# Moving the residual accumulation to GpSimd and peeling the first trip of the top-k-to-expert transition on DVE and PE

A Trainium2 kernel in raw Bass, reviewed for correctness before it was run.

## The reference

~~~python
import math
import jax, jax.numpy as jnp
from jax import lax
import numpy as np
D_MODEL = 2048
BATCH = 1
SEQ = 256
DEPTH = 1
CHUNK = 64
Q_BLOCK = 128
POOL_WINDOWS = (2, 4, 8, 16)
POOL_GROUPS = 4
POOL_WIDTH = D_MODEL // 2
POOL_GROUP_DIM = POOL_WIDTH // POOL_GROUPS
N_HEADS = 8
HEAD_DIM = D_MODEL // 32
V_DIM = 2 * HEAD_DIM
QK_WIDTH = N_HEADS * 2 * HEAD_DIM
ATTN_WIDTH = N_HEADS * V_DIM
N_BRANCHES = 2
IN_COLS = POOL_WIDTH + 2 * QK_WIDTH + ATTN_WIDTH + N_BRANCHES * D_MODEL
NUM_BUCKETS = 32
MAX_DISTANCE = 128
PEER_HEADS = 8
N_KEYS = 128
N_EXPERTS = N_KEYS * N_KEYS
PEER_KEY_DIM = 256
PEER_HALF = PEER_KEY_DIM // 2
PEER_TOPK = 16
PEER_TOKEN_BLOCK = 128
PLE_DIM = 256
ALPHA = (2 * DEPTH) ** 0.25
BETA = (8 * DEPTH) ** -0.25
LN_EPS = 1e-5
MASK_VALUE = -1e30
kernel_name = "hybrid_pool_diffattn_peer_deepnorm"
def layer_norm(x, g, b):
    xf = x.astype(jnp.float32)
    mu = jnp.mean(xf, axis=-1, keepdims=True)
    var = jnp.mean(jnp.square(xf - mu), axis=-1, keepdims=True)
    y = (xf - mu) * lax.rsqrt(var + LN_EPS) * g.astype(jnp.float32) + b.astype(jnp.float32)
    return y.astype(x.dtype)
def rms_norm(x, g):
    xf = x.astype(jnp.float32)
    y = xf * lax.rsqrt(jnp.mean(jnp.square(xf), axis=-1, keepdims=True) + LN_EPS)
    return (y * g.astype(jnp.float32)).astype(x.dtype)
def t5_bucket(rel):
    nb = NUM_BUCKETS // 2
    ret = (rel > 0).astype(jnp.int32) * nb
    n = jnp.abs(rel)
    max_exact = nb // 2
    is_small = n < max_exact
    nf = jnp.maximum(n, 1).astype(jnp.float32)
    large = max_exact + (jnp.log(nf / max_exact) / math.log(MAX_DISTANCE / max_exact)
                         * (nb - max_exact)).astype(jnp.int32)
    large = jnp.minimum(large, nb - 1)
    return ret + jnp.where(is_small, n, large)
def causal_pool_mixer(xp, w_grp, scale):
    B, S, _ = xp.shape
    xf = xp.astype(jnp.float32)
    cs = jnp.pad(jnp.cumsum(xf, axis=1), ((0, 0), (1, 0), (0, 0)))
    t = jnp.arange(S)
    means = []
    for gi, w in enumerate(POOL_WINDOWS):
        lo, hi = gi * POOL_GROUP_DIM, (gi + 1) * POOL_GROUP_DIM
        start = jnp.maximum(t + 1 - w, 0)
        win = jnp.take(cs[..., lo:hi], t + 1, axis=1) - jnp.take(cs[..., lo:hi], start, axis=1)
        cnt = (t + 1 - start).astype(jnp.float32)
        means.append(win / cnt[None, :, None])
    mixed = (jnp.concatenate(means, axis=-1) - xf).astype(xp.dtype)
    grp = mixed.reshape(B, S, POOL_GROUPS, POOL_GROUP_DIM)
    y = jnp.einsum('bsgc,gcd->bsgd', grp, w_grp).reshape(B, S, POOL_WIDTH)
    return y * scale
def diff_attention(q1, q2, k1, k2, v, lam, bias_table):
    B, S = q1.shape[0], q1.shape[1]
    nblk = S // Q_BLOCK
    scale = HEAD_DIM ** -0.5
    kpos = jnp.arange(S)
    kchunk = kpos // CHUNK
    def to_blocks(q):
        return q.reshape(B, nblk, Q_BLOCK, N_HEADS, HEAD_DIM).transpose(1, 0, 2, 3, 4)
    def one_block(args):
        qa, qb, bi = args
        qpos = bi * Q_BLOCK + jnp.arange(Q_BLOCK)
        rel = kpos[None, :] - qpos[:, None]
        bias = jnp.transpose(bias_table[t5_bucket(rel)].astype(jnp.float32), (2, 0, 1))
        mask = kchunk[None, :] <= (qpos // CHUNK)[:, None]
        def probs(q, k):
            s = jnp.einsum('bqhd,bkhd->bhqk', q, k).astype(jnp.float32) * scale + bias
            s = jnp.where(mask, s, MASK_VALUE)
            return jax.nn.softmax(s, axis=-1)
        a = probs(qa, k1) - lam * probs(qb, k2)
        return jnp.einsum('bhqk,bkhe->bqhe', a.astype(v.dtype), v)
    out = lax.map(one_block, (to_blocks(q1), to_blocks(q2), jnp.arange(nblk)))
    return out.transpose(1, 0, 2, 3, 4).reshape(B, S, N_HEADS, V_DIM)
def peer_layer(x, wq, keys1, keys2, u_tab, v_tab):
    B, S, D = x.shape
    q = jnp.einsum('bsd,de->bse', x, wq).reshape(B, S, PEER_HEADS, 2, PEER_HALF)
    s1 = jnp.einsum('bshc,kc->bshk', q[..., 0, :], keys1).astype(jnp.float32)
    s2 = jnp.einsum('bshc,kc->bshk', q[..., 1, :], keys2).astype(jnp.float32)
    v1, i1 = lax.top_k(s1, PEER_TOPK)
    v2, i2 = lax.top_k(s2, PEER_TOPK)
    cand = (v1[..., :, None] + v2[..., None, :]).reshape(B, S, PEER_HEADS, PEER_TOPK * PEER_TOPK)
    cidx = (i1[..., :, None] * N_KEYS + i2[..., None, :]).reshape(B, S, PEER_HEADS, PEER_TOPK * PEER_TOPK)
    vals, pos = lax.top_k(cand, PEER_TOPK)
    ids = jnp.take_along_axis(cidx, pos, axis=-1)
    gates = jax.nn.softmax(vals, axis=-1)
    T = B * S
    nb = T // PEER_TOKEN_BLOCK
    xt = x.reshape(nb, PEER_TOKEN_BLOCK, D)
    ids_t = ids.reshape(nb, PEER_TOKEN_BLOCK, PEER_HEADS * PEER_TOPK)
    g_t = gates.reshape(nb, PEER_TOKEN_BLOCK, PEER_HEADS * PEER_TOPK)
    def one_block(args):
        xb, ib, gb = args
        ug = jnp.take(u_tab, ib, axis=0)
        vg = jnp.take(v_tab, ib, axis=0)
        h = jnp.einsum('td,tkd->tk', xb, ug)
        a = (jax.nn.gelu(h.astype(jnp.float32), approximate=False) * gb).astype(xb.dtype)
        return jnp.einsum('tk,tkd->td', a, vg)
    out = lax.map(one_block, (xt, ids_t, g_t))
    return out.reshape(B, S, D)
def setup_inputs(seed: int = 0) -> dict:
    key = jax.random.key(seed)
    ks = jax.random.split(key, 32)
    f32 = jnp.float32
    nrm = lambda k, shape, s: jax.random.normal(k, shape, f32) * s
    L, D = DEPTH, D_MODEL
    return {
        "x": nrm(ks[0], (BATCH, SEQ, D), 1.0),
        "p": nrm(ks[1], (DEPTH, BATCH, SEQ, PLE_DIM), 1.0),
        "ln_in_g": 1.0 + nrm(ks[2], (D,), 0.02),
        "ln_in_b": nrm(ks[3], (D,), 0.02),
        "w_in": nrm(ks[4], (L, D, IN_COLS), D ** -0.5),
        "pool_grp_w": nrm(ks[5], (L, POOL_GROUPS, POOL_GROUP_DIM, POOL_GROUP_DIM), POOL_GROUP_DIM ** -0.5),
        "pool_scale": 1.0 + nrm(ks[6], (L, POOL_WIDTH), 0.1),
        "lambda_q1": nrm(ks[7], (L, HEAD_DIM), 0.1),
        "lambda_k1": nrm(ks[8], (L, HEAD_DIM), 0.1),
        "lambda_q2": nrm(ks[9], (L, HEAD_DIM), 0.1),
        "lambda_k2": nrm(ks[10], (L, HEAD_DIM), 0.1),
        "subln_g": 1.0 + nrm(ks[11], (L, V_DIM), 0.02),
        "w_branch_pool": nrm(ks[12], (L, POOL_WIDTH, D), POOL_WIDTH ** -0.5 * BETA),
        "w_branch_attn": nrm(ks[13], (L, ATTN_WIDTH, D), ATTN_WIDTH ** -0.5 * BETA),
        "gate_b": nrm(ks[14], (L, N_BRANCHES, D), 0.1),
        "w_out": nrm(ks[15], (L, D, D), D ** -0.5 * BETA),
        "ln1_g": 1.0 + nrm(ks[16], (L, D), 0.02),
        "ln1_b": nrm(ks[17], (L, D), 0.02),
        "peer_wq": nrm(ks[18], (L, D, PEER_HEADS * PEER_KEY_DIM), D ** -0.5),
        "peer_keys1": nrm(ks[19], (L, N_KEYS, PEER_HALF), PEER_HALF ** -0.5),
        "peer_keys2": nrm(ks[20], (L, N_KEYS, PEER_HALF), PEER_HALF ** -0.5),
        "peer_u": nrm(ks[21], (L, N_EXPERTS, D), D ** -0.5),
        "peer_v": nrm(ks[22], (L, N_EXPERTS, D), BETA),
        "ple_w": nrm(ks[23], (L, PLE_DIM, D), PLE_DIM ** -0.5 * BETA),
        "ple_gate_w": nrm(ks[24], (L, D, D), D ** -0.5),
        "ln2_g": 1.0 + nrm(ks[25], (L, D), 0.02),
        "ln2_b": nrm(ks[26], (L, D), 0.02),
        "rel_bias": nrm(ks[27], (NUM_BUCKETS, N_HEADS), 0.5),
    }
def reference(x, p, ln_in_g, ln_in_b, w_in, pool_grp_w, pool_scale,
              lambda_q1, lambda_k1, lambda_q2, lambda_k2, subln_g,
              w_branch_pool, w_branch_attn, gate_b, w_out, ln1_g, ln1_b,
              peer_wq, peer_keys1, peer_keys2, peer_u, peer_v,
              ple_w, ple_gate_w, ln2_g, ln2_b, rel_bias):
    B, S, D = x.shape
    c0 = POOL_WIDTH
    c1 = c0 + QK_WIDTH
    c2 = c1 + QK_WIDTH
    c3 = c2 + ATTN_WIDTH
    x = layer_norm(x, ln_in_g, ln_in_b)
    for i in range(DEPTH):
        h = jnp.einsum('bsd,de->bse', x, w_in[i])
        xp = h[..., :c0]
        q = h[..., c0:c1].reshape(B, S, N_HEADS, 2, HEAD_DIM)
        k = h[..., c1:c2].reshape(B, S, N_HEADS, 2, HEAD_DIM)
        v = h[..., c2:c3].reshape(B, S, N_HEADS, V_DIM)
        g_pre = h[..., c3:].reshape(B, S, N_BRANCHES, D)
        yp = causal_pool_mixer(xp, pool_grp_w[i], pool_scale[i])
        lam_init = 0.8 - 0.6 * math.exp(-0.3 * i)
        lam = (jnp.exp(jnp.sum(lambda_q1[i].astype(jnp.float32) * lambda_k1[i].astype(jnp.float32)))
               - jnp.exp(jnp.sum(lambda_q2[i].astype(jnp.float32) * lambda_k2[i].astype(jnp.float32)))
               + lam_init)
        att = diff_attention(q[..., 0, :], q[..., 1, :], k[..., 0, :], k[..., 1, :], v, lam, rel_bias)
        att = rms_norm(att, subln_g[i]) * (1.0 - lam_init)
        ya = att.reshape(B, S, ATTN_WIDTH)
        gates = jax.nn.sigmoid(g_pre + gate_b[i])
        merged = (gates[..., 0, :] * jnp.einsum('bsc,cd->bsd', yp, w_branch_pool[i])
                  + gates[..., 1, :] * jnp.einsum('bsc,cd->bsd', ya, w_branch_attn[i]))
        y = jnp.einsum('bsd,de->bse', merged, w_out[i])
        x = layer_norm(ALPHA * x + y, ln1_g[i], ln1_b[i])
        f = peer_layer(x, peer_wq[i], peer_keys1[i], peer_keys2[i], peer_u[i], peer_v[i])
        e = jax.nn.sigmoid(jnp.einsum('bsd,de->bse', x, ple_gate_w[i])) * jnp.einsum('bsc,cd->bsd', p[i], ple_w[i])
        x = layer_norm(ALPHA * x + f + e, ln2_g[i], ln2_b[i])
    return x
_drawn_inputs = setup_inputs
def setup_inputs(seed=0):
    import zlib
    import numpy as np
    out = dict(_drawn_inputs(seed))
    spreads = {}
    factors = {'lambda_k1': 187.576,
     'lambda_q2': 5.488,
     'lambda_k2': 8.0,
     'subln_g': 4.167,
     'ln2_g': 20.352,
     'ln2_b': 21.593,
     'lambda_q1': 27.642}
    for name, (base, spread) in spreads.items():
        noise = np.random.default_rng([zlib.crc32(name.encode()), seed]).standard_normal(out[name].shape)
        drawn = base * np.exp(spread * noise) if base else spread * noise
        out[name] = __import__('jax').numpy.asarray(drawn.astype(out[name].dtype))
    for name, factor in factors.items():
        out[name] = (out[name] * factor).astype(out[name].dtype)
    return out
~~~

## The kernel before

This version passed the check below.

Parts that the change does not touch are left out, as marked.

~~~python
import math
from contextlib import ExitStack
import numpy as np
import concourse.bass as bass
from concourse import mybir
F32 = mybir.dt.float32
F32R = mybir.dt.float32r
BF16 = mybir.dt.bfloat16
U32 = mybir.dt.uint32
ALU = mybir.AluOpType
ACT = mybir.ActivationFunctionType
AX = mybir.AxisListType
P = 128
D = 2048
S = 256
NT = S // P
KD = D // P
HEADS = 8
HD = 64
EPS = 1e-5
DEPTH = 1
ALPHA = (2 * DEPTH) ** 0.25
LAM_INIT = 0.8 - 0.6 * math.exp(-0.3 * 0)
SCALE = HD ** -0.5
MASK = -1e30
LOWEST = -3.0e38
NK = 128
TOPK = 16
BUCKETS = 32
MAX_DISTANCE = 128
REL = 512
WINDOWS = (2, 4, 8, 16)
UNIT = 1024
PHASES = [("v", 8), ("qk", 16), ("pool", 8), ("gate", 32), ("grp", 1), ("branch", 16), ("wout", 16),
          ("plew", 2), ("wq", 16), ("pleg", 16), ("u", 128), ("vtab", 128)]
BASE = {}
# ... lines 37 to 40 left out
UNITS = 2 * _c
ACT_LEAD = 3
DVE_LEAD = 1
TOPK_CHUNKS = 64
FIRST_ONES = 104
# ... lines 46 to 76 left out
def hybrid_block_kernel(nc, a, out):
    with ExitStack() as ctx:
        def sem(name):
            return ctx.enter_context(nc.semaphore(name))
# ... lines 81 to 88 left out
        XH = nxt("x_t_hi", [P, KD, S], F32R)
        XL = nxt("x_t_lo", [P, KD, S], F32R)
        RAW = nxt("raw", [P, 4, UNIT])
        HI = nxt("w_hi", [P, 4, UNIT], F32R)
        LO = nxt("w_lo", [P, 2, UNIT], F32R)
        IOTA = nxt("iota", [P, P], BF16)
        I1T = nxt("i1_t", [P, S], BF16)
        I2T = nxt("i2_t", [P, S])
        GATET = nxt("gate_t", [P, S])
        OH = at("onehots", [P, 2, 2, 2, P], word[0])
        oh_end = word[0] + 2 * 2 * 2 * P
        IDENT = nxt("ident", [P, P])
        GB = nxt("gate_b", [P, 32])
        PSC = nxt("pool_scale", [P, 8])
        SUBG = nxt("subln_g", [P, 1])
        INVC = nxt("window_fill", [P, 4, 16])
        NM = nxt("neg_max", [P, 4])
        SM = nxt("exp_sum", [P, 4])
        RC = nxt("exp_recip", [P, 4])
        SSQ = nxt("att_ssq", [P, NT, HEADS])
        SSD = nxt("att_std", [P, NT, HEADS])
        SSR = nxt("att_rstd", [P, NT, HEADS])
        SST = nxt("att_newton", [P, NT, HEADS])
        word[0] = max(word[0], oh_end)
        STATS = nxt("bn", [P, NT, 4, 6])
        MV = nxt("mean_var", [P, NT, 2])
        VE = nxt("var_eps", [P, NT])
        STD = nxt("std", [P, NT])
        RS = nxt("rstd", [P, NT])
        RT = nxt("newton", [P, NT])
        LAM = nxt("lam", [P, 4])
        PAD = nxt("pad", [P, 1])
        GSUM = nxt("gate_sum", [P, 16])
        assert word[0] <= 20440, word[0]
        B0 = 20440
        BUF = at("experts", [P, NK, S], B0)
        QK = at("q_k_t", [P, 2, HEADS, S], B0)
        YAH = at("ya_hi", [P, 8, S], B0, F32R)
        YAL = at("ya_lo", [P, 8, S], B0 + 2048, F32R)
        VT = at("v_t", [P, HEADS, S], B0 + 8320 + 4096)
        V = at("v", [P, NT, 1024], B0 + 4096)
        PEMB = at("p_t", [P, 2, S], B0 + 4096)
        XP = at("pool_in", [P, 8, 16 + S], B0 + 6144)
        QH = at("peer_q", [P, 2, S], B0 + 6144)
        KEYS = at("keys_t", [P, 2, NK], B0 + 6656)
        GT = at("gates_t", [P, 32, S], B0 + 8320)
        LNG = at("ln_gb", [P, 2, D], B0 + 8320)
        PW = at("p_w", [P, NT, D], B0 + 8320 + 4096)
        SIG = at("ple_gate", [P, NT, D], B0 + 8320)
        X0 = at("x0", [P, NT, D], B0 + 16512)
        MH = at("yp_hi", [P, 8, S], B0 + 20608, F32R)
        ML = at("yp_lo", [P, 8, S], B0 + 22656, F32R)
        AH = at("a_hi", [P, 2, S], B0 + 24704, F32R)
        AL = at("a_lo", [P, 2, S], B0 + 25216, F32R)
        BIAS = at("bias", [P, 384], B0 + 25728)
        S0 = at("s_tile0", [P, 2, P], B0 + 26496)
        S1 = at("s_tile1", [P, 2, S], B0 + 26752)
        PT = at("p_t_att", [P, 3, P], B0 + 27264)
        QS = at("q_k_head", [P, 2, S], B0 + 27648)
        ATT = at("att", [P, NT * HEADS, P], B0 + 28160)
        LAMW = at("lam_w", [P, 4, HD], B0 + 30720)
        POOL = at("pool_w", [P, 2, 2, 16 + S], B0 + 30976)
        TBL = at("rel_table", [P, 8], B0 + 32104)
        OHC = at("bucket_onehot", [P, REL], B0 + 28160)
        BR = at("bias_by_rel", [P, REL], B0 + 28672)
        K0 = B0 + FIRST_ONES * S
        RES = at("picks", [P, 3, 2 * HEADS, TOPK], K0)
        S12 = at("tk_s", [P, 2, NK], K0 + 768)
        V16 = at("tk_v", [P, 2, TOPK], K0 + 1024)
        IU = at("tk_iu", [P, 2, TOPK], K0 + 1056, U32)
        IF = at("tk_if", [P, 2, TOPK], K0 + 1088)
        POS = at("tk_pos", [P, TOPK], K0 + 1120, U32)
        AB = at("tk_ab", [P, 2, TOPK], K0 + 1136, U32)
        ABF = at("tk_abf", [P, 2, TOPK], K0 + 1168)
        CAND = at("tk_cand", [P, TOPK, TOPK], K0 + 1200)
        EQ = at("tk_eq", [P, 2, TOPK, TOPK], K0 + 1456)
        PICKS = at("picks_by_tile", [P, 3, NT, P], K0 + 1200)
        SC = at("scores", [P, 2 * HEADS, 2, NK], B0 + 28672)
        TV = at("tk_top", [P, TOPK], K0 + 1968)
        RES2 = at("residual", [P, NT, D], B0)
        LNG2 = at("ln2_gb", [P, 2, D], B0 + 4096)
        PS = ctx.enter_context(nc.psum_tensor("ps", [P, 8, 512], F32))
        bias_dram = nc.dram_tensor("bias_by_rel_dram", [HEADS, P, REL], F32, kind="Internal").ap()
        spill = nc.dram_tensor("residual_dram", [NT, P, D], F32, kind="Internal").ap()
# ... lines 173 to 219 left out
        ypl_ready = sem("ypl_ready")
        sig_ready = sem("sig_ready")
        merged_ready = sem("merged_ready")
        ah_ready = sem("ah_ready")
        al_ready = sem("al_ready")
        n_act = sem("n_act")
        n_dve = sem("n_dve")
        peer_scores = sem("peer_scores")
        peer_sb = sem("peer_sb")
        acc_ready = sem("acc_ready")
        spill_out = sem("spill_out")
        res_in = sem("res_in")
        ones_ready = sem("ones_ready")
        tk_done = sem("tk_done")
        ge_in = sem("ge_in")
        ge_exp = sem("ge_exp")
        picks_ready = sem("picks_ready")
        picks_t = sem("picks_t_done")
        picks_sb = sem("picks_sb")
# ... lines 239 to 244 left out
        block = ctx.enter_context(nc.Block())
        def val(i, per, k):
            return k if i is None else i * per + k
        def n_units(name):
# ... lines 249 to 252 left out
        def _(sp):
            for tt in range(NT):
                sp.dma_start(X0[:, tt, :], a["x"][tt * P:(tt + 1) * P, :]).then_inc(x_in[tt], 16)
            for n in range(2):
                sp.dma_start(LNG[:, n, :], bass.AP(tensor=a["ln_in"].tensor, offset=n * D, ap=[[0, P], [1, D]])
                             ).then_inc(ln_in[0], 16)
            def load(i, per, u, src):
                if u >= 4 or i is not None:
                    sp.wait_ge(lo_ready, val(i, per, u - 3))
                sp.dma_start(RAW[:, u % 4, :], src).then_inc(raw_in[u % 4], 16)
            blocks = {"v": 24, "qk": 8, "pool": 0, "gate": 32}
            def src(name, i, c, half):
                cols = slice(half * UNIT, (half + 1) * UNIT)
                k = val(i, 2, c)
# ... lines 267 to 271 left out
            for name, n in PHASES:
# ... lines 273 to 286 left out
                with sp.Fori(first, n // 2) as i:
                    for j in range(4):
                        load(i, 4, b + j, src(name, i, j // 2, j % 2))
            sp.wait_ge(spill_out, 32)
            for tt in range(NT):
                for half in range(2):
                    cols = slice(half * (D // 2), (half + 1) * (D // 2))
                    sp.wait_ge(out_ready, 2 * tt + half + 1)
                    sp.dma_start(out[0, tt * P:(tt + 1) * P, cols], RES2[:, tt, cols]).then_inc(out_done, 16)
            sp.wait_ge(out_done, 16 * 2 * NT)
        @block.gpsimd
        def _(pool):
            count = [0]
            def step(ins):
                count[0] += 1
                ins.then_inc(pool_self, 1)
# ... lines 303 to 314 left out
            nc.gpsimd.iota(IOTA[:, :], pattern=[[1, P]], base=0, channel_multiplier=0,
                           allow_small_or_imprecise_dtypes=True).then_inc(const_ready, 1)
            nc.gpsimd.memset(XP[:, :, 0:16], 0.0).then_inc(const_ready, 1)
            pool.wait_ge(rel_sb, 1)
            pool.dma_start(bias_dram, BR[0:HEADS, :].unsqueeze(1).to_broadcast([HEADS, P, REL])).then_inc(rel_out, 16)
# ... lines 320 to 331 left out
            with pool.Fori(1, HEADS) as i:
                bias(i)
            pool.wait_ge(yal_ready, 4)
            for k in range(2):
                pool.dma_start(PEMB[:, k, :], a["p_t"][k]).then_inc(keys_in, 16)
            for k in range(2):
                pool.dma_start(KEYS[:, k, :], a["keys_t"][k]).then_inc(keys_in, 16)
            pool.wait_ge(al_ready, KD)
            pool.wait_ge(ah_ready, KD)
            for n in range(2):
                pool.dma_start(LNG[:, n, :], bass.AP(tensor=a["ln1"].tensor, offset=n * D, ap=[[0, P], [1, D]])
                               ).then_inc(ln_in[1], 16)
            for tt in range(NT):
                pool.wait_ge(acc_ready, tt + 1)
                pool.dma_start(spill[tt], X0[:, tt, :]).then_inc(spill_out, 16)
            pool.wait_ge(spill_out, 32)
            nc.gpsimd.memset(BUF[:, TOPK_CHUNKS:FIRST_ONES, :], 1.0).then_inc(ones_ready, 1)
            pool.wait_ge(picks_sb, 1)
            nc.gpsimd.memset(BUF[:, FIRST_ONES:NK, :], 1.0).then_inc(ones_ready, 1)
            pool.wait_ge(al_ready, KD + 2 + KD + 36)
            for piece in range(16):
                n, q = piece // 4, piece % 4
                pool.wait_ge(ah_ready, KD + 2 + KD + 36 + 5 * piece)
# ... lines 355 to 362 left out
        def _(act):
            ch = Chain(act, act_self)
            def conv(i, per, u):
                act.wait_ge(raw_in[u % 4], 16 * val(i, per // 4, u // 4 + 1))
                if u >= 4 or i is not None:
                    act.wait_ge(unit_done, val(i, per, u - 3))
                nc.scalar.activation(HI[:, u % 4, :], RAW[:, u % 4, :], ACT.Copy).then_inc(hi_ready, 1)
            def run(name, iters, per, slots, pre=None, start=0, stop=None, cper=0, handler_first=None):
                b = BASE[name]
                def body(i, off):
# ... lines 373 to 389 left out
            def xt_hi(n, keep):
                for g in range(8):
                    act.wait_ge(xt_done, 8 * n + g + 1)
                    ps = PS[:, g, :].rearrange("p (k t) -> p k t", k=2)
                    if keep:
                        nc.scalar.activation(GT[:, 2 * g:2 * g + 2, :], ps, ACT.Copy)
                    nc.scalar.activation(XH[:, 2 * g:2 * g + 2, :], ps, ACT.Copy).then_inc(xh_ready, 1)
            for u in range(ACT_LEAD):
                conv(None, 4, u)
# ... lines 399 to 404 left out
            def vbody(i, off):
                for j in range(4):
                    conv(i, 4, 2 * off + j + ACT_LEAD)
                    if j % 2:
                        c = j // 2
                        act.wait_ge(unit_done, val(i, 4, BASE["v"] + 2 * c + 2))
                        nc.scalar.activation(VT[:, bass.ds(val(i, 2, c), 1), :], PS[:, 2 * c, 0:S], ACT.Copy) \
                            .then_inc(act_evac, 1)
            vbody(None, 0)
            with act.Fori(1, 4) as i:
                vbody(i, 0)
            def block_out(name, q0, dst, per):
                def make(q):
                    def slot(i, off):
                        act.wait_ge(unit_done, val(i, 2 * per, BASE[name] + 2 * q + 2))
                        nc.scalar.activation(dst(i, q), PS[:, 2 * (q % 2), 0:S], ACT.Copy).then_inc(act_evac, 1)
                    return slot
                return make
# ... lines 423 to 472 left out
            act.wait_ge(small_in, 80)
            act.wait_ge(unit_done, BASE["grp"] + 2)
            for m in range(8):
                nc.scalar.activation(MH[:, m, :], PS[:, m // 2, (m % 2) * S:(m % 2 + 1) * S], ACT.Copy,
# ... lines 477 to 489 left out
            def stage(name, done, src, ah):
                b = BASE[name]
                def pre(i, c):
                    act.wait_ge(unit_done, val(i, 4, b + 2 * c - 2))
                    nc.scalar.activation(ah[:, c % 2, :], src(i, c), ACT.Copy).then_inc(ah_ready, 1)
                return pre
# ... lines 496 to 501 left out
            std_of(2)
            act.wait_ge(unit_done, BASE["plew"] + 4)
            for tt in range(NT):
                for q in range(4):
                    nc.scalar.activation(PW[:, tt, q * 512:(q + 1) * 512], nbank(tt, q), ACT.Copy).then_inc(n_act, 1)
            act.wait_ge(x_ready, 8)
            xt_hi(1, True)
            def score_out(i, head):
                act.wait_ge(peer_scores, head + 1 if i is None else i)
                nc.scalar.activation(SC[:, bass.ds(2 * head if i is None else i * 2 - 2, 2), :, :]
                                     .rearrange("p j f k -> p (j f k)"), PS[:, 4, :], ACT.Copy).then_inc(peer_sb, 1)
            def wq_body(i):
                for j in range(4):
                    conv(i, 4, BASE["wq"] + j + ACT_LEAD)
                    if j % 2:
                        c = j // 2
                        act.wait_ge(unit_done, val(i, 4, BASE["wq"] + 2 * c + 2))
                        nc.scalar.activation(QH[:, c, :], PS[:, 2 * c, 0:S], ACT.Copy).then_inc(act_evac, 1)
                    if j == 1 and i is not None:
                        score_out(i, None)
            wq_body(None)
            with act.Fori(1, HEADS) as i:
                wq_body(i)
            score_out(None, HEADS - 1)
            def x1_t(i, c):
                return GT[:, bass.ds(i * 2 + c, 1), :].rearrange("p a t -> p (a t)")
            run("pleg", 8, 4, {}, pre=stage("pleg", KD + 2, x1_t, AH))
            act.wait_ge(unit_done, BASE["u"])
            for tt in range(NT):
                for q in range(4):
                    nc.scalar.activation(SIG[:, tt, q * 512:(q + 1) * 512], nbank(tt, q), ACT.Sigmoid) \
                        .then_inc(n_act, 1)
            def gelu_a(c):
                def slot(i, off):
                    act.wait_ge(unit_done, val(i, 8, BASE["u"] + 2 * c + 2))
                    nc.scalar.activation(BUF[:, bass.ds(i * 4 + c, 1), :].rearrange("p a t -> p (a t)"),
                                         PS[:, 2 * (c % 2), 0:S], ACT.Gelu).then_inc(act_evac, 1)
                return slot
            act.wait_ge(acc_ready, NT)
            nc.scalar.preload_act_table(ACT.Gelu)
            run("u", 16, 8, {1: gelu_a(0), 3: gelu_a(1), 5: gelu_a(2), 7: gelu_a(3)})
            act.wait_ge(ge_in, 1)
            nc.scalar.activation(RES[:, 2, :, :], RES[:, 2, :, :], ACT.Exp).then_inc(ge_exp, 1)
            nc.scalar.preload_act_table(ACT.Gelu)
            def gelu_b(i):
                for j in range(4):
                    conv(i, 4, BASE["u"] + 2 * TOPK_CHUNKS + j + ACT_LEAD)
                    if j % 2:
                        act.wait_ge(unit_done, val(i, 4, BASE["u"] + 2 * TOPK_CHUNKS + j + 1))
                        ps = PS[:, 2 * (j // 2), 0:S]
                        nc.scalar.activation(ps, ps, ACT.Gelu).then_inc(gelu_ready, 1)
            with act.Fori(0, 32) as i:
                gelu_b(i)
            done = KD + 2 + KD
            def vt_body(i, last):
                for c in range(2):
                    act.wait_ge(unit_done, val(i, 4, BASE["vtab"] + 2 * c - 2 + (252 if last else 0)))
                    k = 126 + c if last else i * 2 + c
                    nc.scalar.activation(XH[:, c, :], BUF[:, bass.ds(k, 1), :].rearrange("p a t -> p (a t)"),
                                         ACT.Copy).then_inc(ah_ready, 1)
                    for j in range(2):
                        u = BASE["vtab"] + 2 * c + j + ACT_LEAD + (252 if last else 0)
                        if u < UNITS or not last:
                            conv(i, 4, u)
            act.wait_ge(g_used, 64)
            act.wait_ge(dve_evac, 80)
            act.wait_ge(unit_done, BASE["vtab"])
            with act.Fori(0, 63) as i:
                vt_body(i, False)
# ... lines 571 to 573 left out
        def _(dve):
            ch = Chain(dve, dve_self)
            v = nc.vector
            def conv(i, per, u):
                dve.wait_ge(hi_ready, val(i, per, u + 1))
                if u >= 2 or i is not None:
                    dve.wait_ge(unit_done, val(i, per, u - 1))
                v.tensor_tensor(LO[:, u % 2, :], RAW[:, u % 4, :], HI[:, u % 4, :].bitcast(F32), ALU.subtract) \
                    .then_inc(lo_ready, 1)
            def newton(dst, x, std, tmp, factor=1.0):
                ch.link(v.reciprocal(dst, std))
                ch.link(v.tensor_tensor(tmp, dst, dst, ALU.mult))
# ... lines 586 to 593 left out
            def centre(x, g, tt):
                ch.tag(v.scalar_tensor_tensor(out=x[:, tt, :], in0=x[:, tt, :], scalar=MV[:, tt, 0:1],
                                              in1=g[:, 0, :], op0=ALU.subtract, op1=ALU.mult))
            def rescale(x, g, tt, half, signal):
                h = slice(half * (D // 2), (half + 1) * (D // 2))
                v.scalar_tensor_tensor(out=x[:, tt, h], in0=x[:, tt, h], scalar=RS[:, tt:tt + 1],
                                       in1=g[:, 1, h], op0=ALU.mult, op1=ALU.add).then_inc(signal, 1)
            def variance():
                v.tensor_scalar(VE[:, :], MV[:, :, 1], EPS, None, ALU.add).then_inc(var_ready, 1)
            def finish_norm(n):
                dve.wait_ge(std_ready, n)
# ... lines 605 to 706 left out
            dve.wait_ge(att_sb, HEADS)
            v.tensor_scalar(SST[:, :, :], SSQ[:, :, :], 1.0 / P, EPS, ALU.mult, ALU.add).then_inc(att_ms, 1)
            dve.wait_ge(att_sd, 1)
            fl = lambda t: t[:, :, :].rearrange("p a b -> p (a b)")
# ... lines 711 to 720 left out
            for m in range(8):
                dve.wait_ge(yph_ready, 2 * (m // 2) + 2)
                v.scalar_tensor_tensor(out=ML[:, m, :], in0=PS[:, m // 2, (m % 2) * S:(m % 2 + 1) * S],
                                       scalar=PSC[:, m:m + 1], in1=MH[:, m, :].bitcast(F32),
                                       op0=ALU.mult, op1=ALU.subtract).then_inc(ypl_ready, 1)
            for b in range(4):
                dve.wait_ge(yah_ready, b + 1)
                v.scalar_tensor_tensor(out=YAL[:, 2 * b:2 * b + 2, :],
                                       in0=PS[:, 4 + b, :].rearrange("p (h t) -> p h t", h=2),
                                       scalar=SUBG[:, 0:1], in1=YAH[:, 2 * b:2 * b + 2, :].bitcast(F32),
                                       op0=ALU.mult, op1=ALU.subtract).then_inc(yal_ready, 1)
            def merge(c):
                def slot(i):
                    dve.wait_ge(unit_done, val(i, 4, BASE["branch"] + 2 * c + 2))
                    dve.wait_ge(sig_ready, i * 2 + c + 1)
                    g = [GT[:, bass.ds(i * 2 + (c + 16 * br), 1), :].rearrange("p a t -> p (a t)")
                         for br in range(2)]
                    ch.tag(v.tensor_tensor(g[0], PS[:, 2 * c, 0:S], g[0], ALU.mult))
                    v.tensor_tensor(g[1], PS[:, 2 * c, S:2 * S], g[1], ALU.mult).then_inc(dve_evac, 1)
                    ch.wait()
                    dve.wait_ge(dve_evac, i * 2 + c + 1)
                    v.tensor_tensor(g[0], g[0], g[1], ALU.add).then_inc(merged_ready, 1)
                return slot
            run("branch", 8, 4, {1: merge(0), 3: merge(1)}, cper=2)
            def stage(name, done, src, ah, al):
                def pre(i, c):
                    dve.wait_ge(ah_ready, val(i, 2, done + c + 1))
                    v.tensor_tensor(al[:, c % 2, :], src(i, c), ah[:, c % 2, :].bitcast(F32), ALU.subtract) \
                        .then_inc(al_ready, 1)
# ... lines 750 to 755 left out
            for half in range(2):
                dve.wait_ge(unit_done, BASE["plew"] - 1 + half)
                for tt, q in ((tt, 2 * half + q) for tt in range(NT) for q in range(2)):
                    x = X0[:, tt, q * 512:(q + 1) * 512]
                    v.scalar_tensor_tensor(out=x, in0=x, scalar=ALPHA, in1=nbank(tt, q), op0=ALU.mult,
                                           op1=ALU.add).then_inc(n_dve, 1)
            for j in range(4):
                conv(None, 4, BASE["plew"] + j + DVE_LEAD)
# ... lines 764 to 770 left out
                    variance()
                    dve.wait_ge(ln_in[1], 32)
                    for tt in range(NT):
                        centre(X0, LNG, tt)
            ch.wait()
            finish_norm(2)
            xt_lo(1)
            run("wq", 8, 4, {})
            run("pleg", 8, 4, {}, pre=stage("pleg", KD + 2, gt_block, AH, AL))
            for tt in range(NT):
                dve.wait_ge(n_act, 8 + 4 * (tt + 1))
                ch.link(v.tensor_tensor(SIG[:, tt, :], SIG[:, tt, :], PW[:, tt, :], ALU.mult))
                v.scalar_tensor_tensor(out=X0[:, tt, :], in0=X0[:, tt, :], scalar=ALPHA, in1=SIG[:, tt, :],
                                       op0=ALU.mult, op1=ALU.add).then_inc(acc_ready, 1)
            def settle():
                ch.wait()
                v.memset(PAD[:, :], 0.0)
            def tk0(i):
                dve.wait_ge(peer_sb, HEADS)
                ch.tag(v.tensor_copy(S12[:, :, :], SC[:, bass.ds(i, 1), :, :].rearrange("p j f k -> p (j f) k")))
                settle()
                for f in range(2):
                    ch.tag(v.max(V16[:, f, 0:8], S12[:, f, :]))
# ... lines 794 to 843 left out
                for f in range(2):
                    ch.tag(v.tensor_reduce(RES[:, f, bass.ds(i, 1), :].rearrange("p a b -> p (a b)"),
                                           EQ[:, f, :, :], AX.X, ALU.add))
                ch.wait()
            run("u", 16, 8, {0: tk0, 1: tk1, 2: tk2, 3: tk3, 4: tk4, 5: tk5, 6: tk6, 7: tk7},
                cper=3 + 4 + 4 + 3 + 3 + 4 + 4 + 3)
            ch.link(v.tensor_copy(GSUM[:, :], RES[:, 2, :, 0]))
            v.tensor_tensor(RES[:, 2, :, :], RES[:, 2, :, :], GSUM[:, :].unsqueeze(2).to_broadcast([P, 16, TOPK]),
                            ALU.subtract).then_inc(ge_in, 1)
            dve.wait_ge(ge_exp, 1)
            ch.link(v.tensor_reduce(GSUM[:, :], RES[:, 2, :, :], AX.X, ALU.add))
            ch.link(v.reciprocal(GSUM[:, :], GSUM[:, :]))
            ch.link(v.tensor_tensor(RES[:, 2, :, :], RES[:, 2, :, :],
                                    GSUM[:, :].unsqueeze(2).to_broadcast([P, 16, TOPK]), ALU.mult))
            for x in range(3):
                for tt in range(NT):
                    ins = v.tensor_copy(PICKS[:, x, tt, :].rearrange("p (h r) -> p h r", r=TOPK),
                                        RES[:, x, tt:16:2, :])
            ins.then_inc(picks_ready, 1)
            dve.wait_ge(picks_t, 1)
            ch.tag(v.tensor_copy(I1T[:, :], PS[:, 6, 0:S]))
            ch.tag(v.tensor_copy(I2T[:, :], PS[:, 6, S:2 * S]))
            v.tensor_copy(GATET[:, :], PS[:, 7, 0:S]).then_inc(picks_sb, 1)
            dve.wait_ge(picks_sb, 1)
            def onehots(i, j):
                if i is not None and j != 1:
                    dve.wait_ge(g_done, i * 4 + (j - 1))
                for r in range(2):
                    t = val(i, 8, 2 * j + r)
                    ch.tag(v.tensor_scalar(OH[:, j % 2, r, 0, :], IOTA[:, :], I1T[:, bass.ds(t, 1)], None, ALU.is_equal))
                    ins = v.tensor_scalar(OH[:, j % 2, r, 1, :], IOTA[:, :], I2T[:, bass.ds(t, 1)],
                                          GATET[:, bass.ds(t, 1)], ALU.is_equal, ALU.mult)
                    if r == 0:
                        ch.tag(ins)
                ins.then_inc(oh_ready, 1)
            def spread(i, c):
                dve.wait_ge(ones_ready, 2)
                dve.wait_ge(gelu_ready, i * 2 + c + 1)
                dst = BUF[:, bass.ds(i * 2 + (TOPK_CHUNKS + c), 1), :].rearrange("p a t -> p (a t)")
                v.tensor_tensor(dst, PS[:, 2 * c, 0:S], dst, ALU.mult).then_inc(dve_evac, 1)
                dve.wait_ge(dve_evac, i * 2 + (16 + c + 1))
                dve.wait_ge(g_done, i * 4 + 2 * c + 2)
                dst = BUF[:, :, bass.ds(i * 8 + 4 * c, 4)].rearrange("p e t -> p t e")
                v.tensor_tensor(dst, PS[:, 4 + c, :].rearrange("p (t e) -> p t e", t=4), dst, ALU.mult) \
                    .then_inc(g_used, 1)
                dve.wait_ge(g_used, i * 2 + c + 1)
            dve.wait_ge(act_evac, 80 + TOPK_CHUNKS)
            onehots(None, 0)
            def u_body(i, last):
                for j in range(4):
                    if not (last and j == 3):
                        onehots(i, j + 1)
                    conv(i, 4, BASE["u"] + 2 * TOPK_CHUNKS + j + DVE_LEAD)
                    if j % 2:
                        spread(i, j // 2)
            with dve.Fori(0, 31) as i:
                ch.enter(i, 12)
                u_body(i, False)
            ch.leave(31)
            u_body(31, True)
            done = KD + 2 + KD
            def vt_body(i, last):
                for c in range(2):
                    dve.wait_ge(ah_ready, val(i, 2, done + c + 1 + (126 if last else 0)))
                    k = 126 + c if last else i * 2 + c
                    v.tensor_tensor(XL[:, c, :], BUF[:, bass.ds(k, 1), :].rearrange("p a t -> p (a t)"),
                                    XH[:, c, :].bitcast(F32), ALU.subtract).then_inc(al_ready, 1)
                    for j in range(2):
                        u = BASE["vtab"] + 2 * c + j + DVE_LEAD + (252 if last else 0)
# ... lines 913 to 919 left out
            for half in range(2):
                dve.wait_ge(unit_done, UNITS - 1 + half)
                for tt in range(NT):
                    for q in (2 * half, 2 * half + 1):
# ... lines 924 to 940 left out
        def _(pe):
            mm = nc.tensor.matmul
            def use(i, per, u, n_hi, n_lo):
                pe.wait_ge(hi_ready, val(i, per, u + 1))
                n_hi()
                pe.wait_ge(lo_ready, val(i, per, u + 1))
                n_lo().then_inc(unit_done, 1)
            def t_unit(i, per, u, bank, half, xh, xl, ks=8, col=0, start=None, stop=None):
                s = (half == 0) if start is None else start
                e = (half == 1) if stop is None else stop
# ... lines 951 to 978 left out
            def turn(n):
                for g in range(8):
                    for k in range(2):
                        for tt in range(NT):
                            if g % 4 == 0 and k == 0:
                                pe.wait_ge(x_ready, 4 * n + 2 * (g // 4) + tt + 1)
                            r = nc.tensor.transpose(PS[:, g, k * S + tt * P:k * S + (tt + 1) * P],
                                                    X0[:, tt, (2 * g + k) * P:(2 * g + k + 1) * P], IDENT[:, :])
                    r.then_inc(xt_done, 1)
            pe.wait_ge(table_in, 32)
            mm(PS[0:HEADS, 0, :], TBL[0:BUCKETS, :], OHC[0:BUCKETS, :], start=True, stop=True).then_inc(rel_mm, 1)
            pe.wait_ge(const_ready, 2)
            pe.wait_ge(rel_sb, 1)
# ... lines 992 to 1018 left out
            with pe.Fori(0, 8) as i:
                for j in range(8):
# ... lines 1021 to 1038 left out
                    if j == 4:
# ... lines 1040 to 1042 left out
                        mm(PS[:, 7, P:2 * P], PT[:, 1, :], vv[0], start=True, stop=False)
                        mm(PS[:, 7, P:2 * P], PT[:, 2, :], vv[1], start=False, stop=True).then_inc(att_out, 1)
            pe.wait_ge(act_evac, 64)
            pe.wait_ge(mix_ready, 4)
            for j in range(2):
# ... lines 1048 to 1052 left out
                for g in range(2):
                    for m in range(2):
                        o = PS[:, 2 * j + g, m * S:(m + 1) * S]
                        n = 0
                        for w, x in ((wh, MH), (wh, ML), (wl, MH)):
                            for k in range(2):
                                r = mm(o, w[:, g, k, m * P:(m + 1) * P], x[:, 2 * (2 * j + g) + k, :],
                                       start=(n == 0), stop=(n == 5))
                                n += 1
                r.then_inc(unit_done, 1)
            pe.wait_ge(att_normed, 1)
            for b in range(4):
                for h in range(2):
                    for tt in range(NT):
                        r = nc.tensor.transpose(PS[:, 4 + b, h * S + tt * P:h * S + (tt + 1) * P],
                                                ATT[:, tt * HEADS + 2 * b + h, :], IDENT[:, :])
                r.then_inc(ya_t, 1)
            pe.wait_ge(ypl_ready, 8)
            pe.wait_ge(yal_ready, 4)
            def branch_unit(i, c, j):
                t_unit(i, 4, BASE["branch"] + 2 * c + j, 2 * c, j, (MH, YAH)[j], (ML, YAL)[j], ks=0, col=j * S,
                       start=True, stop=True)
            for c in range(2):
                for j in range(2):
                    branch_unit(None, c, j)
            with pe.Fori(1, 8) as i:
                for c in range(2):
                    pe.wait_ge(dve_evac, i * 2 + (c - 1))
                    for j in range(2):
                        branch_unit(i, c, j)
            def n_phase(name, iters, done, ah, al, upper=None):
                b = BASE[name]
                for edge in (0, 1, 2):
                    if edge == 1:
# ... lines 1087 to 1096 left out
                    for j in range(4):
# ... lines 1098 to 1101 left out
                        n_unit(None, 4, b + 4 * it + j, ah[:, j // 2, :], al[:, j // 2, :],
                               it == 0 and j < 2, it == iters - 1 and j >= 2)
            pe.wait_ge(dve_evac, 16)
            n_phase("wout", 8, 0, AH, AL)
            pe.wait_ge(n_dve, 4)
            n_phase("plew", 1, KD, AH, AL, upper=lambda: pe.wait_ge(n_dve, 8))
            pe.wait_ge(n_act, 8)
            turn(1)
            pe.wait_ge(keys_in, 64)
# ... lines 1111 to 1116 left out
            def wq_body(i):
                for j in range(4):
                    if j % 2 == 0:
                        pe.wait_ge(act_evac, val(i, 2, 64 + j // 2 - 1))
                    if j < 2 and i is None:
                        pe.wait_ge(xh_ready, 8 + 4 * (j + 1))
# ... lines 1123 to 1128 left out
                            pe.wait_ge(peer_sb, i)
                        key_scores(val(i, 2, 64 + 1), 0)
            wq_body(None)
            with pe.Fori(1, HEADS) as i:
                wq_body(i)
            key_scores(64 + 2 * HEADS, 1).then_inc(peer_scores, 1)
            pe.wait_ge(act_evac, 80)
            pe.wait_ge(peer_sb, 8)
            n_phase("pleg", 8, KD + 2, AH, AL)
            pe.wait_ge(n_act, 16)
            with pe.Fori(0, 16) as i:
                for j in range(8):
                    if j % 2 == 0:
                        pe.wait_ge(act_evac, i * 4 + (80 + j // 2 - 1))
                    t_unit(i, 8, BASE["u"] + j, 2 * (j // 2 % 2), j % 2, XH, XL)
            pe.wait_ge(act_evac, 80 + TOPK_CHUNKS)
            pe.wait_ge(picks_ready, 1)
            for x in range(3):
                for tt in range(NT):
                    o = PS[:, 6, x * S + tt * P:x * S + (tt + 1) * P] if x < 2 else PS[:, 7, tt * P:(tt + 1) * P]
                    r = nc.tensor.transpose(o, PICKS[:, x, tt, :], IDENT[:, :])
            r.then_inc(picks_t, 1)
            def b_body(i):
                for j in range(4):
                    c = j // 2
                    if j % 2 == 0:
                        pe.wait_ge(dve_evac, val(i, 2, 16 + c - 1))
                    t_unit(i, 4, BASE["u"] + 2 * TOPK_CHUNKS + j, 2 * c, j % 2, XH, XL)
                    pe.wait_ge(oh_ready, val(i, 4, j + 1))
                    if j % 2 == 0 and i is not None:
                        pe.wait_ge(g_used, i * 2 + (c - 1))
                    for r2 in range(2):
                        o = (2 * (j % 2) + r2) * P
                        r = mm(PS[:, 4 + c, o:o + P], OH[:, j % 2, r2, 0, :], OH[:, j % 2, r2, 1, :], start=True, stop=True)
                    r.then_inc(g_done, 1)
            b_body(None)
            with pe.Fori(1, 32) as i:
                b_body(i)
            pe.wait_ge(dve_evac, 80)
            pe.wait_ge(g_used, 64)
            n_phase("vtab", 64, KD + 2 + KD, XH, XL)
def kernel(**inputs):
    import concourse.bacc as bacc
    from concourse.bass_utils import run_bass_kernel_spmd
    f = {k: np.ascontiguousarray(v) for k, v in inputs.items()}
    def blocks(w):
        r, c = w.shape
# ... lines 1176 to 1203 left out
    for name, arr in arrays.items():
        given[f"in_{name}"] = np.ascontiguousarray(arr)
        aps[name] = nc.dram_tensor(f"in_{name}", list(arr.shape), F32, kind="ExternalInput").ap()
    out = nc.dram_tensor("out_0", [1, S, D], F32, kind="ExternalOutput").ap()
# ... lines 1208 to 1211 left out
~~~

## The change

The change takes the sum of the scaled residual and the gated embedding off the Vector engine. GpSimd now scales `X0` once its transposes are done, adds the gated term, and spills the result while the expert phase starts. The sigmoid evacuation is split by column half so that TensorE can enter the `u` phase after half of the banks are free. ACT waits for the spill only before it reaches the overlapped part of `BUF`. The first trip of the second `u` loop is peeled on DVE and PE, so that weight conversions and two expert units run while the picks are finished and transposed. The first branch matmuls also wait only for the operand they use.

~~~diff
--- before.py
+++ after.py
@@ -225,9 +225,8 @@
         n_act = sem("n_act")
         n_dve = sem("n_dve")
         peer_scores = sem("peer_scores")
         peer_sb = sem("peer_sb")
-        acc_ready = sem("acc_ready")
         spill_out = sem("spill_out")
         res_in = sem("res_in")
         ones_ready = sem("ones_ready")
         tk_done = sem("tk_done")
@@ -340,10 +339,15 @@
             pool.wait_ge(ah_ready, KD)
             for n in range(2):
                 pool.dma_start(LNG[:, n, :], bass.AP(tensor=a["ln1"].tensor, offset=n * D, ap=[[0, P], [1, D]])
                                ).then_inc(ln_in[1], 16)
+            pool.wait_ge(xt_done, 16)
             for tt in range(NT):
-                pool.wait_ge(acc_ready, tt + 1)
+                step(nc.gpsimd.tensor_scalar(X0[:, tt, :], X0[:, tt, :], ALPHA, None, ALU.mult))
+            pool.wait_ge(n_act, 16)
+            for tt in range(NT):
+                step(nc.gpsimd.tensor_tensor(SIG[:, tt, :], SIG[:, tt, :], PW[:, tt, :], ALU.mult))
+                step(nc.gpsimd.tensor_tensor(X0[:, tt, :], X0[:, tt, :], SIG[:, tt, :], ALU.add))
                 pool.dma_start(spill[tt], X0[:, tt, :]).then_inc(spill_out, 16)
             pool.wait_ge(spill_out, 32)
             nc.gpsimd.memset(BUF[:, TOPK_CHUNKS:FIRST_ONES, :], 1.0).then_inc(ones_ready, 1)
             pool.wait_ge(picks_sb, 1)
@@ -525,22 +529,24 @@
             score_out(None, HEADS - 1)
             def x1_t(i, c):
                 return GT[:, bass.ds(i * 2 + c, 1), :].rearrange("p a t -> p (a t)")
             run("pleg", 8, 4, {}, pre=stage("pleg", KD + 2, x1_t, AH))
-            act.wait_ge(unit_done, BASE["u"])
-            for tt in range(NT):
-                for q in range(4):
+            for half in range(2):
+                act.wait_ge(unit_done, BASE["u"] - 1 + half)
+                for tt, q in ((tt, 2 * half + q) for tt in range(NT) for q in range(2)):
                     nc.scalar.activation(SIG[:, tt, q * 512:(q + 1) * 512], nbank(tt, q), ACT.Sigmoid) \
                         .then_inc(n_act, 1)
             def gelu_a(c):
                 def slot(i, off):
                     act.wait_ge(unit_done, val(i, 8, BASE["u"] + 2 * c + 2))
                     nc.scalar.activation(BUF[:, bass.ds(i * 4 + c, 1), :].rearrange("p a t -> p (a t)"),
                                          PS[:, 2 * (c % 2), 0:S], ACT.Gelu).then_inc(act_evac, 1)
                 return slot
-            act.wait_ge(acc_ready, NT)
             nc.scalar.preload_act_table(ACT.Gelu)
-            run("u", 16, 8, {1: gelu_a(0), 3: gelu_a(1), 5: gelu_a(2), 7: gelu_a(3)})
+            gelus = {1: gelu_a(0), 3: gelu_a(1), 5: gelu_a(2), 7: gelu_a(3)}
+            run("u", 16, 8, gelus, stop=4)
+            act.wait_ge(spill_out, 32)
+            run("u", 16, 8, gelus, start=4)
             act.wait_ge(ge_in, 1)
             nc.scalar.activation(RES[:, 2, :, :], RES[:, 2, :, :], ACT.Exp).then_inc(ge_exp, 1)
             nc.scalar.preload_act_table(ACT.Gelu)
             def gelu_b(i):
@@ -776,13 +782,8 @@
             finish_norm(2)
             xt_lo(1)
             run("wq", 8, 4, {})
             run("pleg", 8, 4, {}, pre=stage("pleg", KD + 2, gt_block, AH, AL))
-            for tt in range(NT):
-                dve.wait_ge(n_act, 8 + 4 * (tt + 1))
-                ch.link(v.tensor_tensor(SIG[:, tt, :], SIG[:, tt, :], PW[:, tt, :], ALU.mult))
-                v.scalar_tensor_tensor(out=X0[:, tt, :], in0=X0[:, tt, :], scalar=ALPHA, in1=SIG[:, tt, :],
-                                       op0=ALU.mult, op1=ALU.add).then_inc(acc_ready, 1)
             def settle():
                 ch.wait()
                 v.memset(PAD[:, :], 0.0)
             def tk0(i):
@@ -849,8 +850,10 @@
                 cper=3 + 4 + 4 + 3 + 3 + 4 + 4 + 3)
             ch.link(v.tensor_copy(GSUM[:, :], RES[:, 2, :, 0]))
             v.tensor_tensor(RES[:, 2, :, :], RES[:, 2, :, :], GSUM[:, :].unsqueeze(2).to_broadcast([P, 16, TOPK]),
                             ALU.subtract).then_inc(ge_in, 1)
+            ub = BASE["u"] + 2 * TOPK_CHUNKS
+            conv(None, 4, ub + 1)
             dve.wait_ge(ge_exp, 1)
             ch.link(v.tensor_reduce(GSUM[:, :], RES[:, 2, :, :], AX.X, ALU.add))
             ch.link(v.reciprocal(GSUM[:, :], GSUM[:, :]))
             ch.link(v.tensor_tensor(RES[:, 2, :, :], RES[:, 2, :, :],
@@ -859,16 +862,17 @@
                 for tt in range(NT):
                     ins = v.tensor_copy(PICKS[:, x, tt, :].rearrange("p (h r) -> p h r", r=TOPK),
                                         RES[:, x, tt:16:2, :])
             ins.then_inc(picks_ready, 1)
+            conv(None, 4, ub + 2)
             dve.wait_ge(picks_t, 1)
             ch.tag(v.tensor_copy(I1T[:, :], PS[:, 6, 0:S]))
             ch.tag(v.tensor_copy(I2T[:, :], PS[:, 6, S:2 * S]))
             v.tensor_copy(GATET[:, :], PS[:, 7, 0:S]).then_inc(picks_sb, 1)
             dve.wait_ge(picks_sb, 1)
             def onehots(i, j):
-                if i is not None and j != 1:
-                    dve.wait_ge(g_done, i * 4 + (j - 1))
+                if j >= 2:
+                    dve.wait_ge(g_done, val(i, 4, j - 1))
                 for r in range(2):
                     t = val(i, 8, 2 * j + r)
                     ch.tag(v.tensor_scalar(OH[:, j % 2, r, 0, :], IOTA[:, :], I1T[:, bass.ds(t, 1)], None, ALU.is_equal))
                     ins = v.tensor_scalar(OH[:, j % 2, r, 1, :], IOTA[:, :], I2T[:, bass.ds(t, 1)],
@@ -877,30 +881,38 @@
                         ch.tag(ins)
                 ins.then_inc(oh_ready, 1)
             def spread(i, c):
                 dve.wait_ge(ones_ready, 2)
-                dve.wait_ge(gelu_ready, i * 2 + c + 1)
-                dst = BUF[:, bass.ds(i * 2 + (TOPK_CHUNKS + c), 1), :].rearrange("p a t -> p (a t)")
+                dve.wait_ge(gelu_ready, val(i, 2, c + 1))
+                dst = BUF[:, bass.ds(val(i, 2, TOPK_CHUNKS + c), 1), :].rearrange("p a t -> p (a t)")
                 v.tensor_tensor(dst, PS[:, 2 * c, 0:S], dst, ALU.mult).then_inc(dve_evac, 1)
-                dve.wait_ge(dve_evac, i * 2 + (16 + c + 1))
-                dve.wait_ge(g_done, i * 4 + 2 * c + 2)
-                dst = BUF[:, :, bass.ds(i * 8 + 4 * c, 4)].rearrange("p e t -> p t e")
+                dve.wait_ge(dve_evac, val(i, 2, 16 + c + 1))
+                dve.wait_ge(g_done, val(i, 4, 2 * c + 2))
+                dst = BUF[:, :, bass.ds(val(i, 8, 4 * c), 4)].rearrange("p e t -> p t e")
                 v.tensor_tensor(dst, PS[:, 4 + c, :].rearrange("p (t e) -> p t e", t=4), dst, ALU.mult) \
                     .then_inc(g_used, 1)
-                dve.wait_ge(g_used, i * 2 + c + 1)
+                dve.wait_ge(g_used, val(i, 2, c + 1))
             dve.wait_ge(act_evac, 80 + TOPK_CHUNKS)
             onehots(None, 0)
+            onehots(None, 1)
+            conv(None, 4, ub + 3)
+            onehots(None, 2)
+            spread(None, 0)
+            conv(None, 4, ub + 4)
+            onehots(None, 3)
+            onehots(None, 4)
+            spread(None, 1)
             def u_body(i, last):
                 for j in range(4):
                     if not (last and j == 3):
                         onehots(i, j + 1)
-                    conv(i, 4, BASE["u"] + 2 * TOPK_CHUNKS + j + DVE_LEAD)
+                    conv(i, 4, ub + j + DVE_LEAD)
                     if j % 2:
                         spread(i, j // 2)
-            with dve.Fori(0, 31) as i:
+            with dve.Fori(1, 31) as i:
                 ch.enter(i, 12)
                 u_body(i, False)
-            ch.leave(31)
+            ch.leave(30)
             u_body(31, True)
             done = KD + 2 + KD
             def vt_body(i, last):
                 for c in range(2):
@@ -1066,15 +1078,15 @@
                     for tt in range(NT):
                         r = nc.tensor.transpose(PS[:, 4 + b, h * S + tt * P:h * S + (tt + 1) * P],
                                                 ATT[:, tt * HEADS + 2 * b + h, :], IDENT[:, :])
                 r.then_inc(ya_t, 1)
-            pe.wait_ge(ypl_ready, 8)
-            pe.wait_ge(yal_ready, 4)
             def branch_unit(i, c, j):
                 t_unit(i, 4, BASE["branch"] + 2 * c + j, 2 * c, j, (MH, YAH)[j], (ML, YAL)[j], ks=0, col=j * S,
                        start=True, stop=True)
             for c in range(2):
                 for j in range(2):
+                    if c == 0:
+                        pe.wait_ge(*((ypl_ready, 8), (yal_ready, 4))[j])
                     branch_unit(None, c, j)
             with pe.Fori(1, 8) as i:
                 for c in range(2):
                     pe.wait_ge(dve_evac, i * 2 + (c - 1))
@@ -1134,37 +1146,50 @@
             key_scores(64 + 2 * HEADS, 1).then_inc(peer_scores, 1)
             pe.wait_ge(act_evac, 80)
             pe.wait_ge(peer_sb, 8)
             n_phase("pleg", 8, KD + 2, AH, AL)
-            pe.wait_ge(n_act, 16)
             with pe.Fori(0, 16) as i:
                 for j in range(8):
                     if j % 2 == 0:
                         pe.wait_ge(act_evac, i * 4 + (80 + j // 2 - 1))
+                        pe.wait_ge(n_act, 12 if j == 0 else 16)
                     t_unit(i, 8, BASE["u"] + j, 2 * (j // 2 % 2), j % 2, XH, XL)
             pe.wait_ge(act_evac, 80 + TOPK_CHUNKS)
-            pe.wait_ge(picks_ready, 1)
-            for x in range(3):
-                for tt in range(NT):
-                    o = PS[:, 6, x * S + tt * P:x * S + (tt + 1) * P] if x < 2 else PS[:, 7, tt * P:(tt + 1) * P]
-                    r = nc.tensor.transpose(o, PICKS[:, x, tt, :], IDENT[:, :])
-            r.then_inc(picks_t, 1)
-            def b_body(i):
+            def turn_picks():
+                pe.wait_ge(picks_ready, 1)
+                for x in range(3):
+                    for tt in range(NT):
+                        o = PS[:, 6, x * S + tt * P:x * S + (tt + 1) * P] if x < 2 else PS[:, 7, tt * P:(tt + 1) * P]
+                        r = nc.tensor.transpose(o, PICKS[:, x, tt, :], IDENT[:, :])
+                r.then_inc(picks_t, 1)
+            def gate_products(i, j):
+                c = j // 2
+                pe.wait_ge(oh_ready, val(i, 4, j + 1))
+                if j % 2 == 0 and i is not None:
+                    pe.wait_ge(g_used, i * 2 + (c - 1))
+                for t in range(2):
+                    o = (2 * (j % 2) + t) * P
+                    r = mm(PS[:, 4 + c, o:o + P], OH[:, j % 2, t, 0, :], OH[:, j % 2, t, 1, :],
+                           start=True, stop=True)
+                r.then_inc(g_done, 1)
+            def b_unit(i, j):
+                c = j // 2
+                if j % 2 == 0:
+                    pe.wait_ge(dve_evac, val(i, 2, 16 + c - 1))
+                t_unit(i, 4, BASE["u"] + 2 * TOPK_CHUNKS + j, 2 * c, j % 2, XH, XL)
+            b_unit(None, 0)
+            b_unit(None, 1)
+            turn_picks()
+            b_unit(None, 2)
+            gate_products(None, 0)
+            gate_products(None, 1)
+            b_unit(None, 3)
+            gate_products(None, 2)
+            gate_products(None, 3)
+            with pe.Fori(1, 32) as i:
                 for j in range(4):
-                    c = j // 2
-                    if j % 2 == 0:
-                        pe.wait_ge(dve_evac, val(i, 2, 16 + c - 1))
-                    t_unit(i, 4, BASE["u"] + 2 * TOPK_CHUNKS + j, 2 * c, j % 2, XH, XL)
-                    pe.wait_ge(oh_ready, val(i, 4, j + 1))
-                    if j % 2 == 0 and i is not None:
-                        pe.wait_ge(g_used, i * 2 + (c - 1))
-                    for r2 in range(2):
-                        o = (2 * (j % 2) + r2) * P
-                        r = mm(PS[:, 4 + c, o:o + P], OH[:, j % 2, r2, 0, :], OH[:, j % 2, r2, 1, :], start=True, stop=True)
-                    r.then_inc(g_done, 1)
-            b_body(None)
-            with pe.Fori(1, 32) as i:
-                b_body(i)
+                    b_unit(i, j)
+                    gate_products(i, j)
             pe.wait_ge(dve_evac, 80)
             pe.wait_ge(g_used, 64)
             n_phase("vtab", 64, KD + 2 + KD, XH, XL)
 def kernel(**inputs):
~~~

## The check

The check is the build for the chip, then a run in the instruction-level simulator with its race detector on. The run must end, and the outputs must be finite and agree with the reference within bounds. The ways it can end:

A. it passes
B. a data race: two accesses to the same memory (SBUF, PSUM or DRAM) that nothing orders, a PSUM bank conflict among them
C. a semaphore race: a wait that different increments can meet, or an increment or clear that is not ordered with a wait and can change what the wait sees
D. deadlock or hang: instructions wait on each other for ever, whether the build finds the cycle, the simulator stops, or the run times out
E. NaN or inf turns up in an output or on the way
F. wrong values: finite, but they differ from the reference by more than the check allows
G. a read of memory that was never written or still holds another tile's data, or an access out of bounds
H. the build refuses the kernel: no space, an operand or instruction that the hardware rules do not allow, or a check of the builder such as low-precision accumulation
I. the chip stops the program with an error

## The review, before the run

**Residual on GpSimd.**
- `pool.wait_ge(xt_done, 16)` follows both turns of eight groups. PE waited for `x_ready` up to 8 before the last of them, so every DVE write and PE read of `X0` is ordered before the scaling.
- XH, XL and GT come from PSUM and never see the scaled copy.
- `n_act` reaches 8 from PW and 16 from SIG, so `pool.wait_ge(n_act, 16)` covers both inputs.
- The visible part of `step` counts and increments `pool_self`. Its wait lies in left-out lines. It receives an instruction already issued, so the wait must follow it, and the spill DMA then starts on finished data.
- The spilled value is still ALPHA·x + sig·pw.

**BUF overlays, 256 words per chunk.**
- SIG covers chunks 32.5–48.5, PW 48.5–64.5 and X0 64.5–80.5.
- The `stop=4` run writes chunks 0–15, where only the dead QK and YAH/YAL lived. Chunks 16–63 come after `act.wait_ge(spill_out, 32)`. That value needs both DMAs, which follow the last GpSimd read of SIG and PW.
- The first ones memset (chunks 64–103) follows the spill. `n_act` 16 implies `unit_done` reached `BASE["u"]`, so AH and AL are free too.
- Without its old wait, DVE starts top-k earlier. It writes from `K0` (chunk 104) up, which is only dead attention storage, and `peer_sb` guards SC.

**Sigmoid halves.**
- `BASE["u"] - 1` means the last half-0 unit is done, the same arithmetic as the existing `plew` evacuation. That unit consumed the last AL, so no GT read remains when SIG overwrites GT.
- PE enters bank 0 at `n_act` 12 and bank 2 at 16.

**Peeled trip, with ub the first unit of the second part.**
- After the `u` run, HI exists through ub+2 and LO through ub.
- `conv(None, 4, ub + 1)` needs `hi_ready` ub+2 and `unit_done` ub, both reachable. ACT has issued those conversions before it waits on `ge_in`, and DVE signals `ge_in` first.
- PE units ub and ub+1 need no picks. `conv(ub + 2)` needs only unit ub. `turn_picks` follows, and unit ub+2 already has its LO.
- Gate products 0 and 1 need `oh_ready` 1 and 2, issued without a `g_done` wait. `conv(ub + 3)` then frees unit ub+3.
- `onehots(None, 2)` needs `g_done` 1, and `spread(None, 0)` needs `gelu_ready` 1 and `g_done` 2. `conv(ub + 4)` needs unit ub+2.
- Onehots 3 and 4 need `g_done` 2 and 3. `spread(None, 1)` needs 4. No cycle appears.

**Reuse in the steady loop.**
- `onehots(i, 1)` still has no wait; the previous spread waited for `g_done` 4i.
- At i=1, PE waits `dve_evac` 17 and `g_used` 1, which the peeled spread provides.
- `OH` overlays `IDENT`, and DVE writes it only after `picks_t`.
- The second ones memset waits for `picks_sb`, so PICKS and RES are dead.
- Transposes use banks 6–7, gate products 4–5, expert units 0 and 2.

**Counts.**
- `oh_ready`: 5 + 30·4 + 3 = 128. `dve_evac`: 16 + 64 = 80. `g_used`: 64.
- Chain tags: 3 + 12 + 30·12 + 9, the same total as before. The second loop contains no `ch.wait`, so starting `ch.enter` at 1 cannot shift a wait inside it. `ch.leave(30)` matches thirty trips.

**Branch.** The first unit reads MH/ML and writes bank 0. `ypl_ready` 8 covers both operands and the reads of banks 0–3. YAL is computed from banks 4–7. The second unit still waits for `yal_ready`.

**Build.** The GpSimd operations touch SBUF only, in fp32. No shown line still uses `acc_ready`.

**Least trusted place:** the hidden helpers, namely the wait in `step`, the `start`/`stop` handling in ACT's `run`, and the meaning of `ch.leave`. Each shown use is consistent with the ordinary meaning.

Chances: A 86%, B 4%, C 2%, D 4%, E 0.5%, F 1.5%, G 0.5%, H 1%, I 0.5%.

Forecast: A

## The result

The version passed the check.

## Which parts matter

Each of these was run through the same check:

- the change without its part at lines 869 to 892 (from `if i is not None and j != 1:`) of the kernel before: deadlocked ("DeadlockException: Deadlock detected! / simulate(): machine quiescent with 39 timeline(s) still parked — deadlock: /   core 0 I-1729: parked on SemWait { wait: SyncWait { sync_type: semaphore, id: 106, ant_name: Some("unit_done"), wait_mode: sem_ge_reg, wait_value: None, wait_reg: Some("Activation_tmp_1726") }, receive_overhead_ns: 8 }")
- the change without its part at lines 1077 to 1166 (from `branch_unit(None, c, j)`) of the kernel before: failed with a data race ("PsumBankConflict: PSUM bank conflict (core 0): Activation READ(ps) and the earlier PE WRITE(ps) both use PSUM bank 0, partitions 0-31, and nothing orders them: the earlier instruction is PE instruction #3269 and engine Activation is only synchronized with PE instructions through #3249. Two engines may not access one 2048-byte PSUM bank within the same 32-partition quadrant at the same time, reads included and whether or not their bytes overlap (here partitions 0-127 on PE and 0-127 on Activation): the bank is one single-ported RAM per partition and the h")

## Why

The version passed the build, the race detector and the comparison. Two runs, each with one part of the change left out, failed, and each shows a part that the rest of the change needs.

**Peeled trip, DVE against PE.** Write `ub` for the first unit of the second `u` part. DVE issues `conv(None, 4, ub + 1)` and `conv(None, 4, ub + 2)` around the gate normalisation, which brings `lo_ready` to ub+3. PE runs units ub and ub+1, transposes the picks and runs unit ub+2. It then takes gate products 0 and 1 and comes to `b_unit(None, 3)`, which needs `lo_ready` ub+4. In the passing version `conv(None, 4, ub + 3)` supplies that. Its `unit_done` wait is for ub+2, which PE has already reached.

Leaving out lines 869 to 892 removes the peeled DVE sequence and keeps the PE peel and `dve.Fori(1, 31)`. DVE then goes from `onehots(None, 0)` into trip 1, issues `onehots(i, 1)`, and its conversion waits for `unit_done` 4 + (ub+1) − 1 = ub+4. PE has finished three units and stands before the fourth, which needs `lo_ready` ub+4. DVE would raise that only after its own wait, so the two engines wait on each other.

In `gelu_b`, ACT waits for the same ub+4 at `j == 3`. It is held up by the cycle and is not its cause. That run deadlocked with Activation parked on `unit_done`. The tool line does not show the other parked engines, so the DVE–PE cycle is read from the code.

**Branch entry.** The two unconditional waits are gone. `pe.wait_ge(*((ypl_ready, 8), (yal_ready, 4))[j])` now stands in front of the first two units. `ypl_ready` 8 comes after each ML operation. Each of those waits on `yph_ready`, so ACT and DVE have finished with banks 0–3 before `branch_unit(None, 0, 0)` writes bank 0.

The run without lines 1077 to 1166 has neither the old waits nor the new one. It failed with a `PsumBankConflict` on bank 0: a PE write, and an Activation read synchronised only through an instruction 20 earlier. Sixteen transposes lie between the last `grp` matmul and the first branch matmul. The distance therefore fits the MH evacuation of bank 0 meeting the first branch unit's matmuls. The message names no source line. That run also put back the old PE order in the second `u` part and the single `n_act` wait, but it stopped on this conflict and says nothing about either.

**Spill and BUF.** SIG starts 8320 words into the area, chunk 32.5. The `stop=4` run writes chunks 0–15. `act.wait_ge(spill_out, 32)` precedes the remaining trips, and 32 needs both DMAs, the second of which is issued after GpSimd's last use of SIG and PW. Without that wait, Gelu trips, which reach chunk 63, could overwrite SIG or PW while GpSimd still uses them (not run).

**Sigmoid halves.** `n_act` stands at 8 after PW. The first half adds 4 and the second 4, so 12 and 16 mark the halves at which PE enters banks 0 and 2. `nbank` is in left-out lines; the passing run is the evidence that the mapping fits.

**Counts.** `oh_ready` ends at 5 + 30·4 + 3 = 128. The one-hot tags are 3 + 12 + 30·12 + 9 = 384, as before. `ch.leave(30)` names the thirty trips; its definition is in left-out lines.

**Not settled.** No run removes `xt_done`, the spill wait, the 12/16 split or the changed `onehots` guard on its own. The wait inside `step` is in left-out lines.

## On a chip

The pass says nothing about speed on a chip, and no hardware run is shown. The Trainium skill's page "GPSIMD Engine Reference" gives GpSimd about half VectorE's rate on two-input elementwise work, over SBUF interfaces shared with VectorE, so whether moving the residual sum there gains time is open.

## The review in hindsight

The forecast of A was right. The step that decided it was walking the peeled trip as an interleaving of DVE and PE: "`conv(ub + 3)` then frees unit ub+3" is exactly the dependency whose removal, with the rest of the peeled DVE sequence, left the machine deadlocked. The branch check, "`ypl_ready` 8 covers both operands and the reads of banks 0–3", names the ordering that fits the bank-0 conflict in the second run.

The review counted the one-hot tags and semaphore totals across peel, loop and tail, and it said which trust rested on left-out helpers. One sentence was loose: of the two spill DMAs, the first is issued before GpSimd's work on the second tile, and it is the second that follows the last read of SIG and PW. The value 32 needs both, so the conclusion stands. The review might also have stated outright that `dve.Fori(1, 31)` depends on the peeled DVE steps.

## What to carry to other kernels

When a loop's first trip is peeled on one engine, check that it and each engine trading semaphores with it still supply every step of that trip, and write out the first wait after the peel with numbers. Here `dve.Fori(1, 31)` without the peeled DVE steps deadlocked.

A wait placed for an operand may also keep two engines out of one PSUM bank. Before moving it, list the bank's earlier reads and writes by other engines: the run with the branch waits gone ended in a bank conflict.
